# A change to a kernel

A Trainium2 kernel in Tile for eight cores. Each change is traced through the code before it is run; then its result is given, and at the end why.

## The inputs

From the reference program:

~~~python
D_MODEL = 2048
BATCH = 1
SEQ = 256
DEPTH = 1
DEC_BATCH = 1
DEC_SEQ = 256
PAST_LEN = 128
D_MIX = D_MODEL
W_RG = D_MIX // 2
RG_BLOCKS = 4
RG_BS = W_RG // RG_BLOCKS
RG_C = 8.0
CONV_W = 4
CONV_LEFT = 2
GLA_HEADS = 4
GLA_DV = (D_MIX - W_RG) // GLA_HEADS
GLA_DK = GLA_DV // 2
GK_RANK = 16
GATE_NORM = 16.0
CHUNK = 64
D_FF = 4 * D_MODEL
EPS = 1e-6
QK_W = GLA_HEADS * GLA_DK
V_W = GLA_HEADS * GLA_DV
P_IN = 2 * W_RG + 2 * QK_W + 2 * V_W + 2 * GK_RANK
kernel_name = 'hymba_style_rglru_gla_encoder'
_drawn_inputs = setup_float32
def setup_float32(seed: int = 0) -> dict:
    key = jax.random.key(0)
    ks = jax.random.split(key, 32)
    f32 = jnp.float32
    def nrm(k, shape, scale):
        return scale * jax.random.normal(k, shape, f32)
    def gain(k, n):
        return 1.0 + 0.05 * jax.random.normal(k, (DEPTH, n), f32)
    def lam(k):
        u = jax.random.uniform(k, (DEPTH, W_RG), f32, 0.9, 0.999)
        sg = u ** (1.0 / RG_C)
        return jnp.log(sg) - jnp.log1p(-sg)
    return {
        'x_prompt': jax.random.normal(ks[0], (BATCH, SEQ, D_MODEL), f32),
        'x_sample': jax.random.normal(ks[1], (DEC_BATCH, DEC_SEQ, D_MODEL), f32),
        'norm_mix_pre': gain(ks[2], D_MODEL),
        'w_in': nrm(ks[3], (DEPTH, D_MODEL, P_IN), D_MODEL ** -0.5),
        'rg_conv_w': nrm(ks[4], (DEPTH, CONV_W, W_RG), CONV_W ** -0.5),
        'rg_conv_b': nrm(ks[5], (DEPTH, W_RG), 0.02),
        'rg_a_w_fwd': nrm(ks[6], (DEPTH, RG_BLOCKS, RG_BS, RG_BS), RG_BS ** -0.5),
        'rg_a_b_fwd': nrm(ks[7], (DEPTH, W_RG), 0.02),
        'rg_i_w_fwd': nrm(ks[8], (DEPTH, RG_BLOCKS, RG_BS, RG_BS), RG_BS ** -0.5),
        'rg_i_b_fwd': nrm(ks[9], (DEPTH, W_RG), 0.02),
        'rg_lambda_fwd': lam(ks[10]),
        'rg_a_w_bwd': nrm(ks[11], (DEPTH, RG_BLOCKS, RG_BS, RG_BS), RG_BS ** -0.5),
        'rg_a_b_bwd': nrm(ks[12], (DEPTH, W_RG), 0.02),
        'rg_i_w_bwd': nrm(ks[13], (DEPTH, RG_BLOCKS, RG_BS, RG_BS), RG_BS ** -0.5),
        'rg_i_b_bwd': nrm(ks[14], (DEPTH, W_RG), 0.02),
        'rg_lambda_bwd': lam(ks[15]),
        'gla_gk_w_fwd': nrm(ks[16], (DEPTH, GK_RANK, QK_W), GK_RANK ** -0.5),
        'gla_gk_b_fwd': nrm(ks[17], (DEPTH, QK_W), 0.1),
        'gla_gk_w_bwd': nrm(ks[18], (DEPTH, GK_RANK, QK_W), GK_RANK ** -0.5),
        'gla_gk_b_bwd': nrm(ks[19], (DEPTH, QK_W), 0.1),
        'gla_norm': gain(ks[20], GLA_DV),
        'w_out': nrm(ks[21], (DEPTH, D_MIX, D_MODEL), D_MIX ** -0.5),
        'norm_mix_post': gain(ks[22], D_MODEL),
        'norm_ffn_pre': gain(ks[23], D_MODEL),
        'w_up': nrm(ks[24], (DEPTH, D_MODEL, D_FF), D_MODEL ** -0.5),
        'w_down': nrm(ks[25], (DEPTH, D_FF, D_MODEL), D_FF ** -0.5),
        'norm_ffn_post': gain(ks[26], D_MODEL),
    }
def setup_float32(seed=0):
    import zlib
    import numpy as np
    out = dict(_drawn_inputs(seed))
    spreads = {}
    factors = {'rg_a_b_fwd': 40.523,
     'rg_i_b_fwd': 23.885,
     'rg_a_b_bwd': 42.371,
     'rg_i_b_bwd': 21.993,
     'gla_gk_b_fwd': 3.536,
     'gla_gk_b_bwd': 3.623}
    for name, (base, spread) in spreads.items():
        noise = np.random.default_rng([zlib.crc32(name.encode()), seed]).standard_normal(out[name].shape)
        drawn = base * np.exp(spread * noise) if base else spread * noise
        out[name] = __import__('jax').numpy.asarray(drawn.astype(out[name].dtype))
    for name, factor in factors.items():
        out[name] = (out[name] * factor).astype(out[name].dtype)
    return out
def setup_inputs():
    return {k: jnp.asarray(v).astype(jnp.bfloat16) for k, v in setup_float32(0).items()}
~~~

## The kernel

This version passes the check below. Parts that the changes do not touch are left out, as marked.

~~~python
import ml_dtypes
import numpy as np
import concourse.bass as bass
from concourse import mybir
F32 = mybir.dt.float32
BF = mybir.dt.bfloat16
ACT = mybir.ActivationFunctionType
OP = mybir.AluOpType
G8 = [list(range(8))]
D = 2048
EPS = 1e-6
NB = ("core_a", "core_b")
ALL = ("core_a", "core_b", "hbm")
def input_shard_spec():
    s = {
        "rg_conv_w": (None, None, NB),
        "rg_conv_b": (None, NB),
        "gla_gk_w_fwd": (None, None, NB),
        "gla_gk_w_bwd": (None, None, NB),
        "gla_gk_b_fwd": (None, NB),
        "gla_gk_b_bwd": (None, NB),
        "w_up": (None, None, ALL),
        "w_down": (None, ALL, None),
    }
    for d in ("fwd", "bwd"):
        s["rg_a_w_" + d] = (None, NB, None, None)
        s["rg_i_w_" + d] = (None, NB, None, None)
        s["rg_a_b_" + d] = (None, NB)
        s["rg_i_b_" + d] = (None, NB)
        s["rg_lambda_" + d] = (None, NB)
# ... lines 31 to 41 stand in the diff
    for j in range(128):
        for i in range(128):
            if j // 64 == i // 64:
# ... lines 45 to 59 stand in the diff
    pid = nc.partition_id()
    n256 = (pid // 2) * 256
    n128 = (pid // 2) * 128
    s_id = pid & 1
    xs = [ins["x_prompt"], ins["x_sample"]]
    cm_d = nc.inline_tensor(_consts(), name="c_cm")
    ET = mybir.EngineType
    with tc.sbuf_pool(name="sb", bufs=1) as pool, tc.sbuf_pool(name="wk", bufs=2) as wk, \
            tc.psum_pool(name="pm", bufs=5) as pm, tc.psum_pool(name="pt", bufs=2) as pt, \
            tc.psum_pool(name="ps", bufs=1) as ps, \
            tc.manual_schedule(engines={ET.PE, ET.Activation, ET.DVE, ET.Pool, ET.SP}):
        def sb(shape, dt, name, tag=None):
            return pool.tile(shape, dt, name=name, tag=tag or name)
        def mm_tile():
            return pm.tile([128, 512], F32, name="mm")
        prm_r = [sb([12, 128], BF, "prm_r%d" % i) for i in range(2)]
        r0 = 0
        prm_ops = []
        def prow_load(ap, n):
            nonlocal r0
            prm_ops.append((r0, n, ap))
            r0 += n
            return r0 - n
        def rows(nm):
            return ins[nm][0].rearrange("(m c) -> m c", c=128)
        i_cw = prow_load(ins["rg_conv_w"][0].rearrange("j (m c) -> (j m) c", c=128), 8)
        i_cb = prow_load(rows("rg_conv_b"), 2)
        i_gkb, i_ab, i_lam = [], [], []
        for d in ("fwd", "bwd"):
            i_gkb.append(prow_load(rows("gla_gk_b_" + d), 1))
        for d in ("fwd", "bwd"):
            i_ab.append(prow_load(rows("rg_a_b_" + d), 2))
            prow_load(rows("rg_i_b_" + d), 2)
        for d in ("fwd", "bwd"):
            i_lam.append(prow_load(rows("rg_lambda_" + d), 2))
# ... lines 95 to 103 stand in the diff
        P.dma_start(out=prow[:], in_=ins["norm_mix_pre"][0].rearrange("(r c) -> r c", c=128))
        P.dma_start(out=gkw[0:16, 0, :], in_=ins["gla_gk_w_fwd"][0])
        P.dma_start(out=gkw[16:32, 1, :], in_=ins["gla_gk_w_bwd"][0])
        for i, (a, n, ap) in enumerate(prm_ops):
            (S if i < 3 else P).dma_start(out=prm_r[a // 12][a % 12:a % 12 + n, :], in_=ap)
        rgw = [sb([128, 2, 256], BF, "rgw%d" % i) for i in range(4)]
        def load_rgw(i):
            nm = "rg_%s_w_%s" % (("a", "i")[i % 2], ("fwd", "bwd")[i // 2])
            Q.dma_start(out=rgw[i][:], in_=ins[nm][0, 0].rearrange("(k p) c -> p k c", p=128))
        x_sb = sb([128, 2, D], BF, "x_sb")
        w_in = ins["w_in"][0].rearrange("(k p) c -> p k c", p=128)
        def load_x(s):
            for a in range(2):
                Q.dma_start(out=x_sb[:, a, :], in_=xs[s][0, a * 128:(a + 1) * 128, :], cond=(s_id == s))
        def win(off, n, name, eng=Q):
            t = sb([128, 16, n], BF, name)
            eng.dma_start(out=t[:], in_=w_in[:, :, off])
            return t
        load_x(0)
        load_x(1)
        w_lr = win(bass.ds(5120, 32), 32, "w_lr", S)
        w_rx = win(bass.ds(n256, 256), 256, "w_rx", S)
# ... lines 126 to 134 stand in the diff
            load_rgw(i)
        w_gt = win(bass.ds(n256 + 1024, 256), 256, "w_gt")
        Q.dma_start(out=w_qk[:, 1], in_=w_in[:, :, bass.ds(n128 + 2560, 128)])
# ... lines 138 to 144 stand in the diff
                        in_=xs[s][0, bass.ds(pid * 32, 32), :].rearrange("(h t) (j f) -> (t j) h f", h=2, j=4))
        w_o = sb([128, 4, D], BF, "w_o")
        wod = ins["w_out"][0]
        for h in range(2):
            Q.dma_start(out=w_o[:, 2 * h:2 * h + 2, :],
                        in_=wod[bass.ds(n256 + 1024 * h, 256), :].rearrange("(k p) c -> p k c", p=128))
        w_u = sb([128, 16, 1024], BF, "w_u")
        wud = ins["w_up"][0].rearrange("(k p) c -> p k c", p=128)
        def load_wu(eng, c):
            eng.dma_start(out=w_u[:, :, c * 256:(c + 1) * 256], in_=wud[:, :, c * 256:(c + 1) * 256])
        for c in range(2):
            load_wu(Q, c)
        epsb = sb([128, 1], F32, "epsb")
        V.memset(epsb[:], EPS)
        oneb = sb([128, 1], F32, "oneb")
        V.memset(oneb[:], 16.0 + 2.0 ** -19)
        dum = sb([128, 1], F32, "dum")
        S.activation(dum[:], epsb[:], ACT.Abs_reciprocal_sqrt)
        onesf = sb([128, 128], F32, "onesf")
        V.memset(onesf[:], 1.0)
        onesb = sb([128, 128], BF, "onesb")
        V.memset(onesb[:], 1.0)
        ones1 = sb([128, 256], F32, "ones1")
        V.memset(ones1[:], 1.0)
        PC = sb([128, 2, 257], F32, "PC")
        V.memset(PC[:, :, 0:1], 0.0)
        xp = sb([128, 2, 259], BF, "xp")
        V.memset(xp[:, :, 0:2], 0.0)
        V.memset(xp[:, :, 258:259], 0.0)
        identf = sb([128, 128], F32, "identf")
        V.tensor_copy(identf[:], ident)
        wpT = sb([128, 16], F32, "wpT")
        t0 = ps.tile([128, 16], BF, name="small")
        T.transpose(t0[:], prow[:], ident[0:16, 0:16])
        V.tensor_copy(wpT[:], t0[:])
        xT = sb([128, 16, 256], BF, "xT")
        ss = sb([128, 2], F32, "ss")
        tps = [pm.tile([128, 4, 2, 128], BF, name="mm") for _ in range(4)]
        for a in range(2):
            for g in range(4):
                for k in range(4):
                    kk = g * 4 + k
                    T.transpose(tps[g][:, k, a, :], x_sb[:, a, kk * 128:(kk + 1) * 128], ident)
                V.tensor_tensor(xT[:, g * 4:g * 4 + 4, a * 128:(a + 1) * 128], tps[g][:, :, a, :],
                                wpT[:, g * 4:g * 4 + 4].unsqueeze(2).to_broadcast([128, 4, 128]), OP.mult)
            junk = wk.tile([128, D], BF, name="part")
            S.activation(junk[:], x_sb[:, a, :], ACT.Square, accum_out=ss[:, a:a + 1])
        rt = sb([128, 2], F32, "rt")
        S.activation(rt[:], ss[:], ACT.Abs_reciprocal_sqrt, bias=epsb[:], scale=1.0 / D)
        S.activation(dum[:], epsb[:], ACT.Exp)
        def proj(w, m0, m, ps_out):
            for k in range(16):
                T.matmul(ps_out, w[:, k, m0:m0 + m], xT[:, k, :], start=(k == 0), stop=(k == 15))
        def half(m):
            return slice(m * 256, (m + 1) * 256)
        pl = pt.tile([32, 256], F32, name="tp")
        proj(w_lr, 0, 32, pl[:])
        prm = sb([128, 24], F32, "prm")
        def prm_load(i):
            t1 = ps.tile([128, 12], BF, name="small")
            T.transpose(t1[:], prm_r[i][:], ident[0:12, 0:12])
            V.tensor_copy(prm[:, i * 12:i * 12 + 12], t1[:])
        prm_load(0)
        cdg = sb([128, 8, 128], BF, "cdg")
        for i in range(8):
            V.tensor_scalar(cdg[:, i, :], ident, prm[:, i_cw + i:i_cw + i + 1], None, OP.mult)
        px = mm_tile()
        proj(w_rx, 0, 128, px[:, half(0)])
        dg = sb([128, 2, 128], F32, "dg")
        rbp = ps.tile([128, 256], F32, name="small")
        for a in range(2):
            V.tensor_scalar(dg[:, a, :], identf[:], rt[:, a:a + 1], None, OP.mult)
            T.matmul(rbp[:, a * 128:(a + 1) * 128], onesf[:], dg[:, a, :], start=True, stop=True)
        rb = sb([128, 256], F32, "rb")
        V.tensor_copy(rb[:], rbp[:])
        lrT = sb([32, 256], BF, "lrT")
        V.tensor_tensor(lrT[:], pl[:], rb[0:32, :], OP.mult)
        proj(w_rx, 128, 128, px[:, half(1)])
        V.tensor_tensor(xp[:, :, 2:258], px[:].rearrange("p (m t) -> p m t", m=2),
                        rb[:].unsqueeze(1).to_broadcast([128, 2, 256]), OP.mult)
# ... lines 225 to 227 left out
        pg = mm_tile()
        for d in range(2):
            T.matmul(pg[:, half(d)], gkw[:, d, :], lrT[:], start=True, stop=True)
        yb = sb([128, 516], F32, "yb")
        ya = sb([128, 516], F32, "ya")
        for d in range(2):
            V.tensor_scalar(yb[:, half(d)], pg[:, half(d)], prm[:, i_gkb[d]:i_gkb[d] + 1], None, OP.add)
        V.tensor_copy(yb[:, 512:516], prm[:, i_lam[0]:i_lam[0] + 4])
        S.activation(ya[:], yb[:], ACT.Abs)
        S.activation(ya[:], ya[:], ACT.Exp, scale=-1.0)
        S.activation(ya[:], ya[:], ACT.Ln, bias=1.0)
        S.activation(dum[:], epsb[:], ACT.Exp)
        pq = mm_tile()
        proj(w_q, 0, 128, pq[:, 0:256])
        pc = mm_tile()
        xc = sb([128, 2, 256], BF, "xc")
        for m in range(2):
            for j in range(4):
                T.matmul(pc[:, half(m)], cdg[:, j * 2 + m, :], xp[:, m, j:j + 256], start=(j == 0), stop=(j == 3))
        qk = sb([128, 2, 256], F32, "qk")
        V.scalar_tensor_tensor(qk[:, 0, :], pq[:, 0:256], 128 ** -0.5, rb[:], OP.mult, OP.mult)
        for m in range(2):
            V.tensor_scalar(xc[:, m, :], pc[:, half(m)], prm[:, i_cb + m:i_cb + m + 1], None, OP.add)
        V.scalar_tensor_tensor(yb[:], yb[:], 0.0, ya[:], OP.min, OP.subtract)
        hc = sb([128, 4], F32, "hc")
        V.tensor_scalar(hc[:], yb[:, 512:516], 4.0, None, OP.mult)
        for d in range(2):
            V.tensor_tensor_scan(PC[:, d, 1:257], ones1[:], yb[:, half(d)], 0.0, OP.mult, OP.add)
        Rr = sb([128, 2, 2, 128], F32, "Rr")
        refs = PC[:, :, 64:193:128].unsqueeze(3).to_broadcast([128, 2, 2, 128])
        P.tensor_tensor(Rr[:, 0], PC[:, 0, 1:257].rearrange("p (b t) -> p b t", b=2), refs[:, 0], OP.subtract)
        P.tensor_tensor(Rr[:, 1], refs[:, 1], PC[:, 1, 0:256].rearrange("p (b t) -> p b t", b=2), OP.subtract)
        cx = sb([128, 2, 2], F32, "cx")
        V.tensor_tensor(cx[:], PC[:, :, 128:193:64], PC[:, :, 64:129:64], OP.subtract)
        gz = sb([128, 2, 256], BF, "gz")
        gw = sb([128, 2, 256], BF, "gw")
        pgt0 = mm_tile()
        proj(w_gt, 0, 128, pgt0[:, 0:256])
        V.scalar_tensor_tensor(gz[:, 0, :], pgt0[:, 0:256], -1.0, rb[:], OP.mult, OP.mult)
        rg_all = sb([128, 12, 256], F32, "rg_all")
        a_t, rs_t, ix_t = rg_all[:, 0:4], rg_all[:, 4:8], rg_all[:, 8:12]
        ths = []
        th_all = sb([128, 4, 2, 256], F32, "th_all", tag="hall0")
        for c in range(4):
            d, m = c // 2, c % 2
            pr = mm_tile()
            th = th_all[:, c]
            for g in range(2):
                for k in range(2):
                    T.matmul(pr[:, half(g)], rgw[d * 2 + g][:, k, m * 128:(m + 1) * 128], xc[:, k, :],
                             start=(k == 0), stop=(k == 1))
            for g in range(2):
                S.activation(th[:, g, :], pr[:, half(g)], ACT.Tanh, scale=0.5,
                             bias=hb_[:, d * 4 + g * 2 + m:d * 4 + g * 2 + m + 1])
            ths.append(th)
            V.scalar_tensor_tensor(ix_t[:, c], th[:, 1, :], 1.0, xc[:, m, :], OP.add, OP.mult)
        for c in range(4):
            S.activation(a_t[:, c], ths[c][:, 0, :], ACT.Exp, scale=hc[:, c:c + 1], bias=hc[:, c:c + 1])
            P.tensor_tensor(rs_t[:, c], a_t[:, c], a_t[:, c], OP.mult)
        pgt1 = mm_tile()
        proj(w_gt, 128, 128, pgt1[:, 0:256])
        V.scalar_tensor_tensor(gz[:, 1, :], pgt1[:, 0:256], -1.0, rb[:], OP.mult, OP.mult)
        V.tensor_tensor(gw[:], gz[:], gz[:], OP.mult)
        V.tensor_scalar(gw[:], gw[:], 0.044715, 1.0, OP.mult, OP.add)
        V.tensor_tensor(gw[:], gw[:], gz[:], OP.mult)
        EF_t = sb([128, 2, 2, 256], F32, "EF", tag="hall0")
        EF = [EF_t[:, i] for i in range(2)]
        FF = [sb([128, 2, 256], BF, "FF%d" % i) for i in range(2)]
        FX = [[sb([128, 128], BF, "FX%d%d" % (i, d)) for d in range(2)] for i in range(2)]
        for i in range(2):
            S.activation(EF[i], Rr[:].rearrange("p d b t -> p d (b t)"), ACT.Exp, scale=(1.0 - 2 * i) / 16)
        S.activation(cx[:], cx[:], ACT.Exp, scale=1.0 / 16)
        def factors(i, eng):
            eng.tensor_tensor(FF[i][:], qk[:, i, :].unsqueeze(1).to_broadcast([128, 2, 256]), EF[i], OP.mult)
            for d in range(2):
                blk = 1 - d if i == 0 else d
                eng.tensor_scalar(FX[i][d][:], FF[i][:, d, blk * 128:blk * 128 + 128], cx[:, d, blk:blk + 1], None, OP.mult)
        factors(0, P)
        S.activation(gw[:], gw[:], ACT.Tanh, scale=-0.7978845608028654)
        sz = sb([128, 2, 256], BF, "sz")
        st = sb([128, 2, 256], BF, "st")
        psgs = []
        for m in range(2):
            psg = mm_tile()
            proj(w_g, m * 128, 128, psg[:, 0:256])
            psgs.append(psg)
        V.tensor_tensor(sz[:, 0, :], psgs[0][:, 0:256], rb[:], OP.mult)
        S.activation(st[:, 0, :], sz[:, 0, :], ACT.Tanh, scale=0.5)
        for c in range(4):
            V.scalar_tensor_tensor(ix_t[:, c], rs_t[:, c], 1.0, ix_t[:, c], OP.subtract, OP.mult)
        V.scalar_tensor_tensor(gw[:], gw[:], 1.0, gz[:], OP.add, OP.mult)
        V.tensor_tensor(sz[:, 1, :], psgs[1][:, 0:256], rb[:], OP.mult)
        S.activation(st[:, 1, :], sz[:, 1, :], ACT.Tanh, scale=0.5)
        S.activation(dum[:], epsb[:], ACT.Abs_reciprocal_sqrt)
# ... lines 322 to 328 stand in the diff
        V.tensor_copy(prm2[:], t2_[:])
        wfT = prm2[:, 0:16]
        gnh = sb([128, 2], F32, "gnh")
        V.tensor_scalar(gnh[:], prm2[:, 16:18], 0.5, None, OP.mult)
        pk = mm_tile()
        proj(w_k, 0, 128, pk[:, 0:256])
        V.scalar_tensor_tensor(st[:], st[:], 1.0, sz[:], OP.add, OP.mult)
        V.tensor_tensor(qk[:, 1, :], pk[:, 0:256], rb[:], OP.mult)
        factors(1, V)
        A = [sb([128, 256], BF, "A%d" % j) for j in range(2)]
        mm = lambda o, l, r: T.matmul(o, l, r, start=True, stop=True)
        def scores(blk):
            qF, kF, qB, kB = [FF[i][:, d, blk * 128:(blk + 1) * 128] for d, i in ((0, 0), (0, 1), (1, 0), (1, 1))]
            pa = pt.tile([128, 192], F32, name="tp")
            mm(pa[:, 64:128], kF, qF[:, 64:128])
            mm(pa[0:64, 0:64], kF[:, 0:64], qF[:, 0:64])
            mm(pa[64:128, 0:64], kB[:, 64:128], qB[:, 0:64])
            mm(pa[0:64, 128:192], kB[:, 0:64], qB[:, 0:64])
            mm(pa[64:128, 128:192], kB[:, 64:128], qB[:, 64:128])
            t2 = wk.tile([128, 64], BF, name="t2")
            dst = A[blk][:, blk * 128:(blk + 1) * 128]
            V.tensor_tensor(dst, pa[:, 0:128], maskX, OP.mult)
            V.tensor_tensor(t2[:], pa[:, 128:192], maskY, OP.mult)
            for h in range(2):
                dq = A[blk][h * 64:h * 64 + 64, blk * 128 + h * 64:blk * 128 + h * 64 + 64]
                V.tensor_tensor(dq, dq, t2[h * 64:h * 64 + 64, :], OP.add)
        vt = sb([128, 2, 256], BF, "vt")
        def vproj(a):
            pv = mm_tile()
            for k in range(16):
                T.matmul(pv[:, 0:256], xT[:, k, a * 128:(a + 1) * 128], w_v[:, k, :], start=(k == 0), stop=(k == 15))
            S.activation(vt[:, a, :], pv[:, 0:256], ACT.Copy, scale=rt[:, a:a + 1])
        us = {}
        def rg_u(d, m):
            c = d * 2 + m
            us[d, m] = wk.tile([128, 256], F32, name="u_", bufs=4)
            P.tensor_tensor(us[d, m][:], ix_t[:, c], rs_t[:, c], OP.mult)
        def rg_scan(m):
            for d in range(2):
                u, a_ = us[d, m], a_t[:, d * 2 + m]
                if d == 0:
                    V.tensor_tensor_scan(u[:], a_, u[:], 0.0, OP.mult, OP.add)
                else:
                    V.tensor_tensor_scan(u[:, ::-1], a_[:, ::-1], u[:, ::-1], 0.0, OP.mult, OP.add)
            hm = wk.tile([128, 256], F32, name="hsum")
            V.tensor_tensor(hm[:], us[0, m][:], us[1, m][:], OP.add)
            return hm
        mixT = sb([128, 4, 2, 8, 16], BF, "mixT")
        def tok(ap):
            return ap.rearrange("p (s h t) -> p s h t", s=8, h=2)
        def mix(i):
            return mixT[:, i, :, :, :].rearrange("p h s t -> p s h t")
        for m in range(2):
# ... lines 382 to 393 stand in the diff
        for d in range(2):
            j, i = (0, 1) if d == 0 else (1, 0)
            pa = mm_tile()
            T.matmul(pa[:, 0:128], FX[1][d][:], FX[0][d][:], start=True, stop=True)
            S.copy(A[j][:, i * 128:(i + 1) * 128], pa[:, 0:128])
        vproj(1)
        V.tensor_tensor(mix(0), tok(hm0[:]), tok(gw[:, 0, :]), OP.mult)
        hm1 = rg_scan(1)
        V.tensor_tensor(mix(1), tok(hm1[:]), tok(gw[:, 1, :]), OP.mult)
        po = mm_tile()
        for m in range(2):
            for j in range(2):
                T.matmul(po[:, half(m)], vt[:, j, m * 128:(m + 1) * 128], A[j][:], start=(j == 0), stop=(j == 1))
        osq = sb([128, 2, 256], BF, "osq")
        S.activation(osq[:], po[:].rearrange("p (m t) -> p m t", m=2), ACT.Square)
        pcsA = [mm_tile() for _ in range(4)]
        def wout(pcs, h, ks, c):
            for k in ks:
                T.matmul(pcs[c][:], mixT[:, k, h, :, :].rearrange("p s t -> p (s t)"),
                         w_o[:, k, c * 512:(c + 1) * 512], start=(k == 0), stop=(k == 3))
        for c in range(4):
            wout(pcsA, 0, (0,), c)
        pss = ps.tile([128, 256], F32, name="small")
        for m in range(2):
            T.matmul(pss[:], onesb[:], osq[:, m, :], start=(m == 0), stop=(m == 1))
        ro = sb([128, 256], F32, "ro")
        S.activation(ro[:], pss[:], ACT.Abs_reciprocal_sqrt, scale=1.0 / 256, bias=epsb[:])
        for c in range(4):
            wout(pcsA, 0, (1,), c)
        og = sb([128, 2, 256], F32, "og")
        for m in range(2):
            V.scalar_tensor_tensor(og[:, m, :], po[:, half(m)], gnh[:, m:m + 1], st[:, m, :], OP.mult, OP.mult)
        for m in range(2):
            V.tensor_tensor(mix(2 + m), tok(og[:, m, :]), tok(ro[:]), OP.mult)
        w_d = [sb([128, 8, 512], BF, "w_d%d" % c, tag=("w_gt", "w_g", "w_v", "xT")[c]) for c in range(4)]
# ... lines 429 to 436 stand in the diff
        def evac(i, out, in_):
            if i % 2:
                S.copy(out, in_)
            else:
                V.tensor_copy(out, in_)
        def a2a(cc, rcv, part, sem):
# ... lines 443 to 448 stand in the diff
            def mid_sel(h, js):
                if h not in pmx:
                    pmx[h] = pt.tile([128, 512], F32, name="tp")
                for j in js:
                    T.matmul(pmx[h][:], ZA[:, 3 - j:131 - j], rcvm_t[:, h, j * 512:(j + 1) * 512],
                             start=(j == 0), stop=(j == 3))
            def finish_mid(h):
                s1 = wk.tile([128, 1], F32, name="s1")
# ... lines 457 to 463 stand in the diff
                r1 = wk.tile([128, 1], F32, name="r1")
                S.activation(r1[:], pst[:], ACT.Abs_reciprocal_sqrt, scale=1.0 / D, bias=epsb[:])
                x1b = wk.tile([128, 512], BF, name="x1b")
                hT = sb([128, 2, 4, 2, 32], BF, "hT%d" % h)
                incs = []
                for qh in range(2):
                    cs = slice(qh * 256, qh * 256 + 256)
                    V.scalar_tensor_tensor(x1b[:, cs], tm[:, cs], r1[:], xres[:, h, cs], OP.mult, OP.add)
                    yield
                    tp = pt.tile([128, 2, 128], BF, name="tp")
                    for q in range(2):
                        T.transpose(tp[:, q, :], x1b[:, qh * 256 + q * 128:qh * 256 + q * 128 + 128], ident)
                    V.tensor_tensor(hT[:, qh].rearrange("p j q s -> p q j s"),
                                    tp[:].rearrange("p q (s j) -> p q j s", j=4),
                                    wfT.rearrange("p (j q) -> p q j", j=4)[:, qh * 2:qh * 2 + 2].unsqueeze(3)
                                    .to_broadcast([128, 2, 4, 32]), OP.mult)
# ... lines 480 to 498 stand in the diff
            for c in range(4):
                wout(pcsA, 0, (2, 3), c)
                evac(c, part[:, c * 512:(c + 1) * 512], pcsA[c][:])
                if c % 2:
                    incA.append(a2a(cc, rcvm_t[:, 0, hal[c // 2]], part[:, hal[c // 2]], sems[c // 2]))
            load_wu(P, 2)
            for i in range(2):
                cc.wait_inc(sems[i], incA[i], acquire=[rcvm_t[:, 0, hal[i]]])
            part = wk.tile([128, D], BF, name="part")
            for c in range(4):
                pcs = mm_tile()
                for k in range(4):
                    T.matmul(pcs[:], mixT[:, k, 1, :, :].rearrange("p s t -> p (s t)"),
                             w_o[:, k, c * 512:(c + 1) * 512], start=(k == 0), stop=(k == 3))
                if c == 3:
                    next(fin0)
                    next(fin0)
                    V.tensor_copy(part[:, 1536:1792], pcs[:, 0:256])
                    S.copy(part[:, 1792:2048], pcs[:, 256:512])
                else:
                    evac(c, part[:, c * 512:(c + 1) * 512], pcs[:])
                if c == 1:
                    mid_sel(0, (0, 1))
                if c == 2:
                    mid_sel(0, (2, 3))
            partB = part
            def up(pu, h, f, qh):
                for i in range(8):
                    k = (i // 2) * 4 + qh * 2 + i % 2
                    T.matmul(pu[:, 0:256], w_u[:, k, f * 128:(f + 1) * 128],
                             hall[h][:, qh, :, i * 32:(i + 1) * 32].rearrange("p r (s t) -> p s r t", s=2),
                             start=(qh == 0 and i == 0), stop=(qh == 1 and i == 7))
            def up_out(pu, h, f):
                rl = wk.tile([128, 256], F32, name="rl")
# ... lines 533 to 540 stand in the diff
            cc.wait_inc(sems[2], incB, acquire=[rcvm_t[:, 1]])
            pus = [mm_tile() for _ in range(4)]
            for f in range(4):
                up(pus[f], 0, f, 0)
            next(fin0, None)
            mid_sel(1, range(4))
            next(fin1)
            for f in range(4):
                up(pus[f], 0, f, 1)
                up_out(pus[f], 0, f)
                if f == 3:
                    for c in range(4):
                        load_wd(P, c)
                if f < 3:
                    next(fin1)
                if f == 2:
                    next(fin1)
            for h in range(2):
                for f in range(4 if h == 0 else 0, 8):
                    pu = mm_tile()
# ... lines 561 to 574 stand in the diff
                last = b == 3
                rcv = rcvd_t[h][:, s]
                waits[b] = []
                for c in range(4):
                    pd = mm_tile()
                    for k in range(8):
                        T.matmul(pd[:], uT[:, k, h, s * 128:(s + 1) * 128], w_d[c][:, k, :],
                                 start=(k == 0), stop=(k == 7))
                    cs = slice(c * 512, (c + 1) * 512)
                    if last and c == 3:
                        V.tensor_copy(part[:, 1536:1792], pd[:, 0:256])
                        S.copy(part[:, 1792:2048], pd[:, 256:512])
                    else:
                        evac(c, part[:, cs], pd[:])
                    if last and c % 2:
# ... lines 590 to 647 stand in the diff
~~~

## The check

Each version is built for the chip and then run in the instruction-level simulator with its race detector on. The run must end, and the outputs must be finite and agree with the reference within bounds. A version can fail by a data race, a semaphore race, a deadlock, NaN or inf, wrong values, a read of memory that it has not written, or a refusal by the build. The simulator fills memory that was never written with NaN and refuses most reads of bytes that still belong to an earlier tile. Tile gives a tile its slot at its first write; tiles of one tag take their slots in the order in which the code first writes them, while other ready work may be reordered; a deadlock over slots is found when the kernel is built.

## Change 1, to the kernel above

~~~diff
--- before.py
+++ after.py
@@ -31,11 +31,11 @@
     return s
 def _consts():
     ident = np.eye(128, dtype=np.float32)
-    z = np.zeros((128, 68), np.float32)
+    z = np.zeros((128, 136), np.float32)
     za = np.zeros((128, 132), np.float32)
     for p in range(128):
         r, t = p // 16, p % 16
-        z[p, t * 4 + 3] = 1
+        z[p, t * 8 + 7] = 1
         za[p, (r % 2) * 64 + t * 4 + 3] = 1
     mx = np.ones((128, 128), np.float32)
     my = np.zeros((128, 64), np.float32)
@@ -45,15 +45,10 @@
                 mx[j, i] = 1.0 if i >= j else 0.0
         for i in range(64):
             my[j, i] = 1.0 if i <= j % 64 else 0.0
-    bs = np.zeros((128, 128), np.float32)
-    for p in range(128):
-        for q in range(128):
-            if p // 4 == q // 4:
-                bs[p, q] = 1
-    eb = np.zeros((128, 128), np.float32)
-    for q in range(128):
-        eb[q % 4, q] = 1
-    return np.concatenate([ident, mx, my, z, za, bs, eb], 1).astype(ml_dtypes.bfloat16)
+    i = np.arange(128)
+    bs4 = (i[:, None] // 4 == i[None, :] // 4).astype(np.float32)
+    bs8 = (i[:, None] // 8 == i[None, :] // 8).astype(np.float32)
+    return np.concatenate([ident, mx, my, z, za, bs4, bs8], 1).astype(ml_dtypes.bfloat16)
 def kernel(tc, ins, outs):
     nc = tc.nc
     V, S, P, T, Q = nc.vector, nc.scalar, nc.gpsimd, nc.tensor, nc.sync
@@ -95,9 +90,9 @@
         assert r0 == 24
         idt = sb([128, 128], BF, "idt")
         P.dma_start(out=idt[:], in_=cm_d[:, 0:128])
-        cmb = sb([128, 776], BF, "cmb")
+        cmb = sb([128, 844], BF, "cmb")
         ident, maskX, maskY = idt[:], cmb[:, 128:256], cmb[:, 256:320]
-        Z, ZA = cmb[:, 320:388], cmb[:, 388:520]
+        Z, ZA = cmb[:, 320:456], cmb[:, 456:588]
         gkw = sb([32, 2, 128], BF, "gkw")
         V.memset(gkw[:], 0.0)
         prow = sb([16, 128], BF, "prow")
@@ -126,9 +121,6 @@
         prow2 = sb([18, 128], BF, "prow2")
         Q.dma_start(out=prow2[0:16, :], in_=rows("norm_ffn_pre"))
         Q.dma_start(out=prow2[16:18, :], in_=rows("gla_norm"))
-        wrow = sb([4, 2, 512], BF, "wrow")
-        for i, nm in enumerate(("norm_mix_post", "norm_ffn_post")):
-            Q.dma_start(out=wrow[:, i, :], in_=ins[nm][0].rearrange("(j f) -> j f", j=4))
         w_qk = sb([128, 2, 16, 128], BF, "w_q")
         Q.dma_start(out=w_qk[:, 0], in_=w_in[:, :, bass.ds(n128 + 2048, 128)])
         for i in range(4):
@@ -138,7 +130,13 @@
         w_q, w_k = w_qk[:, 0], w_qk[:, 1]
         w_g = win(bass.ds(n256 + 4096, 256), 256, "w_g")
         w_v = win(bass.ds(n256 + 3072, 256), 256, "w_v")
-        Q.dma_start(out=cmb[:, 128:776], in_=cm_d[:, 128:776])
+        Q.dma_start(out=cmb[:, 128:844], in_=cm_d[:, 128:844])
+        wpost = sb([128, 512], BF, "wpost")
+        Q.dma_start(out=wpost[:].rearrange("(a j) f -> a j f", j=4),
+                    in_=ins["norm_mix_post"][0].rearrange("(j f) -> j f", j=4).unsqueeze(0).to_broadcast([32, 4, 512]))
+        wfin = sb([128, 256], BF, "wfin")
+        Q.dma_start(out=wfin[:].rearrange("(a j) f -> a j f", j=8),
+                    in_=ins["norm_ffn_post"][0].rearrange("(j f) -> j f", j=8).unsqueeze(0).to_broadcast([16, 8, 256]))
         xres = sb([128, 2, 512], BF, "xres")
         for s in range(2):
             Q.dma_start(out=xres[s * 64:s * 64 + 64, :, :],
@@ -322,7 +320,9 @@
         for m in range(2):
             S.activation(rs_t[:, m::2], rs_t[:, m::2], ACT.Abs_reciprocal_sqrt, scale=-16.0, bias=oneb[:])
         bsum = sb([128, 128], F32, "bsum")
-        V.tensor_copy(bsum[:], cmb[:, 520:648])
+        V.tensor_copy(bsum[:], cmb[:, 588:716])
+        bsum8 = sb([128, 128], F32, "bsum8")
+        V.tensor_copy(bsum8[:], cmb[:, 716:844])
         prm2 = sb([128, 18], F32, "prm2")
         t2_ = ps.tile([128, 18], BF, name="small")
         T.transpose(t2_[:], prow2[:], ident[0:18, 0:18])
@@ -382,12 +382,6 @@
             for d in range(2):
                 rg_u(d, m)
         vproj(0)
-        wbc = sb([128, 2, 512], BF, "wbc")
-        for i in range(2):
-            pw = mm_tile()
-            T.matmul(pw[:], cmb[0:4, 648:776], wrow[:, i, :], start=True, stop=True)
-            S.copy(wbc[:, i, :], pw[:])
-        wpost, wfin = wbc[:, 0, :], wbc[:, 1, :]
         hm0 = rg_scan(0)
         scores(0)
         scores(1)
@@ -429,8 +423,8 @@
         wdd = ins["w_down"][0].rearrange("(k p) c -> p k c", p=128)
         def load_wd(eng, c):
             eng.dma_start(out=w_d[c][:], in_=wdd[:, :, c * 512:(c + 1) * 512])
-        x1 = sb([128, 2, 512], F32, "x1")
-        e2 = sb([128, 2], F32, "e2")
+        x1 = sb([128, 4, 256], F32, "x1")
+        e2 = sb([128, 4], F32, "e2")
         hall = [sb([128, 2, 8, 256], BF, "hall%d" % h, tag=("hall0", "rg_all")[h]) for h in range(2)]
         rcvm_t = sb([128, 2, D], BF, "rcvm", tag="w_q")
         uT = sb([128, 8, 2, 256], BF, "uT", tag="x_sb")
@@ -443,6 +437,10 @@
             return cc.remote_dma_broadcast_einops(rcv, part, remote_sem=sem,
                                                   rearrange="R (S t) f -> S (R t) f", sizes={"t": 16})
         hal = (slice(0, 1024), slice(1024, 2048))
+        def keep_warm(n, rhs):
+            pw = mm_tile()
+            for _ in range(n):
+                T.matmul(pw[:], ident, rhs, start=True, stop=True)
         with tc.collective(replica_groups=G8, shared_outs=[rcvm_t[:], hall[0][:], hall[1][:]], sems=7) as cc:
             sems = list(cc.sems)
             pmx = {}
@@ -457,7 +455,7 @@
                 jk = wk.tile([128, 512], BF, name="jk")
                 S.activation(jk[:], pmx[h][:], ACT.Square, accum_out=s1[:])
                 tm = wk.tile([128, 512], F32, name="tm")
-                V.tensor_tensor(tm[:], pmx[h][:], wpost, OP.mult)
+                V.tensor_tensor(tm[:], pmx[h][:], wpost[:], OP.mult)
                 yield
                 pst = ps.tile([128, 1], F32, name="small")
                 T.matmul(pst[:], bsum[:], s1[:], start=True, stop=True)
@@ -480,19 +478,26 @@
                     incs.append(cc.remote_dma_broadcast_einops(
                         hall[h][:, qh], hT[:, qh].rearrange("p j q s -> p (j q s)"),
                         remote_sem=sems[3 + 2 * h + qh], repeat="R p f -> S p R f"))
-                V.scalar_tensor_tensor(x1[:, h, :], tm[:], r1[:], xres[:, h, :], OP.mult, OP.add)
-                s2 = wk.tile([128, 1], F32, name="s2")
-                S.activation(jk[:], x1[:, h, :], ACT.Square, accum_out=s2[:])
+                x1h = sb([128, 512], F32, "x1h%d" % h, tag=("qk", "Rr")[h])
+                V.scalar_tensor_tensor(x1h[:], tm[:], r1[:], xres[:, h, :], OP.mult, OP.add)
+                for s in range(2):
+                    for c in range(2):
+                        Q.dma_start(out=x1[c::2, h * 2 + s, :], in_=x1h[s * 64:s * 64 + 64, c * 256:(c + 1) * 256])
                 yield
                 for qh in range(2):
                     cc.wait_inc(sems[3 + 2 * h + qh], incs[qh], acquire=[hall[h][:, qh]])
                 yield
-                pst2 = ps.tile([128, 1], F32, name="small")
-                T.matmul(pst2[:], bsum[:], s2[:], start=True, stop=True)
-                ms = wk.tile([128, 1], F32, name="ms")
+            def stat_mid():
+                s2 = wk.tile([128, 4], F32, name="s2")
+                jk = wk.tile([128, 512], BF, name="jk")
+                for b in range(4):
+                    S.activation(jk[:, 0:256], x1[:, b, :], ACT.Square, accum_out=s2[:, b:b + 1])
+                pst2 = ps.tile([128, 4], F32, name="small")
+                T.matmul(pst2[:], bsum8[:], s2[:], start=True, stop=True)
+                ms = wk.tile([128, 4], F32, name="ms")
                 V.tensor_scalar(ms[:], pst2[:], 1.0 / D, EPS, OP.mult, OP.add)
                 V.tensor_tensor(ms[:], ms[:], ms[:], OP.mult)
-                V.tensor_scalar(e2[:, h:h + 1], ms[:], EPS, None, OP.mult)
+                V.tensor_scalar(e2[:], ms[:], EPS, None, OP.mult)
             fin0 = finish_mid(0)
             part = wk.tile([128, D], BF, name="part")
             incA = []
@@ -533,8 +538,11 @@
                 S.activation(rl, pu[:, 0:256], ACT.Relu)
                 V.tensor_tensor(uT[:, f, h, :], rl, rl, OP.mult)
             fin1 = finish_mid(1)
-            for _ in range(2):
-                next(fin0)
+            keep_warm(3, w_o[:, 0, 0:512])
+            next(fin0)
+            keep_warm(3, w_o[:, 0, 0:512])
+            next(fin0)
+            keep_warm(5, w_o[:, 0, 0:512])
             incB = a2a(cc, rcvm_t[:, 1], partB[:], sems[2])
             next(fin0)
             load_wu(P, 3)
@@ -561,14 +569,15 @@
                     up(pu, h, f, 0)
                     up(pu, h, f, 1)
                     up_out(pu, h, f)
-                    if h == 0 and f == 4:
-                        next(fin1, None)
+                    if h == 1 and f == 5:
+                        stat_mid()
         rcvd_t = [sb([128, 2, D], BF, "rcvd%d" % h, tag=("w_rx", "w_q")[h]) for h in range(2)]
-        yall_t = sb([128, 8192], BF, "yall", tag="w_o")
-        with tc.collective(replica_groups=G8, shared_outs=[rcvd_t[0][:], rcvd_t[1][:], yall_t[:]], sems=10) as cc:
+        yall = sb([128, 4, 8, 256], BF, "yall", tag="w_o")
+        with tc.collective(replica_groups=G8, shared_outs=[rcvd_t[0][:], rcvd_t[1][:], yall[:]], sems=10) as cc:
             sems = list(cc.sems)
             waits = {}
             pfs = {}
+            outd = [outs[i][0].rearrange("(r h t) (j f) -> h (t j) r f", h=2, t=16, j=8) for i in range(2)]
             def down(h, s, hooks):
                 part = wk.tile([128, D], BF, name="part")
                 b = h * 2 + s
@@ -590,58 +599,67 @@
                         sem = sems[3 + c // 2]
                         waits[b].append((sem, a2a(cc, rcv[:, hal[c // 2]], part[:, hal[c // 2]], sem), rcv[:, hal[c // 2]]))
                     elif c == 3:
-                        waits[b].append((sems[b], a2a(cc, rcv, part[:], sems[b]), rcv))
-                    if c in hooks:
-                        hooks[c]()
-            def arrive(b):
+                        rv = rcv.rearrange("p (r f) -> p r f", r=8)
+                        waits[b].append((sems[b], cc.remote_dma_broadcast_einops(
+                            rv, part[:], remote_sem=sems[b],
+                            rearrange="R (S t) (j f) -> S (t j) R f", sizes={"t": 16, "j": 8}), rcv))
+                    for fn in hooks.get(c, ()):
+                        fn()
+            def reduce_(b):
                 for sem, n_, ap in waits[b]:
                     cc.wait_inc(sem, n_, acquire=[ap])
-            def rows_of(s):
-                return slice(s * 64, s * 64 + 64)
-            def sel(h, s):
-                rw = rows_of(s)
-                pf = pt.tile([128, 512], F32, name="tp")
-                arrive(h * 2 + s)
-                for j in range(4):
-                    T.matmul(pf[rw, :], Z[:, 3 - j:67 - j], rcvd_t[h][:, s, j * 512:(j + 1) * 512],
-                             start=(j == 0), stop=(j == 3))
+                rcv = rcvd_t[b // 2][:, b % 2]
+                if b == 3:
+                    pf = pt.tile([128, 256], F32, name="tp")
+                    for j in range(8):
+                        T.matmul(pf[:], Z[:, 7 - j:135 - j], rcv[:, j * 256:(j + 1) * 256], start=(j == 0), stop=(j == 7))
+                    f_ = pf[:]
+                else:
+                    ta, tb = [wk.tile([128, 512], F32, name="tm") for _ in range(2)]
+                    V.tensor_tensor(ta[:], rcv[:, 0:512], rcv[:, 512:1024], OP.add)
+                    V.tensor_tensor(tb[:], rcv[:, 1024:1536], rcv[:, 1536:2048], OP.add)
+                    V.tensor_tensor(ta[:], ta[:], tb[:], OP.add)
+                    fs = wk.tile([128, 256], F32, name="rl")
+                    V.tensor_tensor(fs[:], ta[:, 0:256], ta[:, 256:512], OP.add)
+                    f_ = fs[:]
                 s1 = wk.tile([128, 1], F32, name="s1")
                 jk = wk.tile([128, 512], BF, name="jk")
-                S.activation(jk[rw, :], pf[rw, :], ACT.Square, accum_out=s1[rw, :])
-                tm = wk.tile([128, 512], F32, name="tm")
-                V.tensor_tensor(tm[rw, :], pf[rw, :], wfin[rw, :], OP.mult)
-                pfs[h, s] = s1, tm
-            def norm(h, s):
-                rw = rows_of(s)
-                s1, tm = pfs[h, s]
+                S.activation(jk[:, 0:256], f_, ACT.Square, accum_out=s1[:])
+                tmf = wk.tile([128, 256], F32, name="tmf")
+                V.tensor_tensor(tmf[:], f_, wfin[:], OP.mult)
+                pfs[b] = s1, tmf
+            def norm(b):
+                s1, tmf = pfs[b]
                 pst = ps.tile([128, 1], F32, name="small")
-                T.matmul(pst[rw, :], bsum[rw, rw], s1[rw, :], start=True, stop=True)
+                T.matmul(pst[:], bsum8[:], s1[:], start=True, stop=True)
                 r1 = wk.tile([128, 1], F32, name="r1")
-                S.activation(r1[rw, :], pst[rw, :], ACT.Abs_reciprocal_sqrt, scale=1.0 / D, bias=e2[rw, h:h + 1])
-                y = wk.tile([128, 512], BF, name="y")
-                pfs[h, s] = []
-                n_ = 2 if (h, s) == (1, 1) else 1
+                S.activation(r1[:], pst[:], ACT.Abs_reciprocal_sqrt, scale=1.0 / D, bias=e2[:, b:b + 1])
+                y = wk.tile([128, 256], BF, name="y")
+                V.scalar_tensor_tensor(y[:], tmf[:], r1[:], x1[:, b, :], OP.mult, OP.add)
+                pfs[b] = y
+            def send(b):
+                y = pfs[b]
+                n_ = 2 if b == 3 else 1
+                pfs[b] = []
                 for i in range(n_):
-                    cs = slice(i * 512 // n_, (i + 1) * 512 // n_)
-                    V.scalar_tensor_tensor(y[rw, cs], tm[rw, cs], r1[rw, :], x1[rw, h, cs], OP.mult, OP.add)
-                    sem = sems[5 + h * 2 + s + i]
-                    dst = yall_t[rw, h * 4096:h * 4096 + 4096].rearrange(
-                        "p (i r f) -> p i r f", i=n_, r=8)[:, i]
-                    pfs[h, s].append((sem, cc.remote_dma_broadcast_einops(dst, y[rw, cs], remote_sem=sem,
-                                                                          repeat="R p f -> S p R f"), dst, cs))
-            def store(h, s):
-                for sem, n_, dst, cs in pfs[h, s]:
+                    rw = slice(i * 128 // n_, (i + 1) * 128 // n_)
+                    dst = yall[rw, b]
+                    pfs[b].append((sems[5 + b + i], cc.remote_dma_broadcast_einops(
+                        dst, y[rw, :], remote_sem=sems[5 + b + i], repeat="R p f -> S p R f"), dst, rw))
+            def store(b):
+                for sem, n_, dst, rw in pfs[b]:
                     cc.wait_inc(sem, n_, acquire=[dst])
-                    Q.dma_start(out=outs[s][0].rearrange("(r h t) (j f) -> h (t j) r f", h=2, t=16, j=4)[h][:, :, cs], in_=dst)
-            def hooks(h, s):
-                return {1: lambda: sel(h, s), 2: lambda: norm(h, s)}
+                    Q.dma_start(out=outd[b % 2][b // 2][rw], in_=dst)
+            L = lambda fn, b: (lambda: fn(b))
             down(0, 0, {})
-            down(0, 1, hooks(0, 0))
-            store(0, 0)
-            down(1, 0, hooks(0, 1))
-            store(0, 1)
-            down(1, 1, hooks(1, 0))
-            store(1, 0)
-            sel(1, 1)
-            norm(1, 1)
-            store(1, 1)
+            down(0, 1, {1: [L(reduce_, 0)], 2: [L(norm, 0)]})
+            send(0)
+            down(1, 0, {1: [L(reduce_, 1), L(store, 0)], 2: [L(norm, 1)]})
+            send(1)
+            down(1, 1, {1: [L(reduce_, 2), L(store, 1)], 2: [L(norm, 2), L(send, 2)]})
+            store(2)
+            keep_warm(7, w_d[0][:, 0, :])
+            reduce_(3)
+            norm(3)
+            send(3)
+            store(3)
~~~

### Trace

1. Hunks in order.
- `_consts`: Z becomes 136 wide with `z[p, t*8+7]`; `bs4`, `bs8` replace `bs`, `eb`.
- `cmb` becomes 844 wide; the Z and ZA slices move.
- `wrow`, the two `pw` matmuls and `wbc` go. `wpost` [128,512] and `wfin` [128,256] are filled by broadcast DMAs on `Q`.
- `bsum8` is added.
- `x1` becomes [128,4,256] and `e2` [128,4].
- `keep_warm` writes unread `mm` tiles.
- `finish_mid` writes `x1h` (tags `qk`, `Rr`) and scatters it by `Q` into `x1`; `stat_mid` replaces its tail.
- The last collective: `yall` is [128,4,8,256], blocks 0 to 2 use a new remote rearrangement and DVE sums, block 3 uses Z; `send` is split from `norm`.

2. Constant columns. 128+128+64 = 320, Z to 456, ZA to 588, bs4 to 716, bs8 to 844. The slices `320:456`, `456:588`, `588:716`, `716:844` agree, and the DMA fills `128:844`. `cmb[:, 0:128]` stays unwritten, but `ident` is `idt[:]`. The only reader of the old 648:776 was the removed matmul. Closed.

3. `wpost`. Destination `wpost[:].rearrange("(a j) f -> a j f", j=4)` has dims [4 rows,32], [1 row,4], [1,512]; the source repeats 4 rows 32 times. Values: partition 4a+j receives weight row j, which matches the mid layout `s*64+t*4+j`. `wfin` gives partition 8a+j row j of 256, matching `t*8+j`. Suspicion: does j step partitions in a later dim? The Trainium skill's DMA page warns that an SBUF side whose non-leading dim steps whole partitions builds but mis-addresses on the chip, the partition coming from dim 0 alone. Here a and j are adjacent and fold into one uniform partition dim of 128, unlike that page's `(k p) f -> p k f`, where order changes; but the zero-step source does not fold with them. Whether the builder sends the destination as one partition walk is not printed. The logical access covers exactly the 128 rows of the tile. This stays open as a risk.

4. `x1` scatter. `x1[c::2, h*2+s, :]` takes `x1h[s*64:s*64+64, c*256:(c+1)*256]`. Row t*4+j goes to 2(t*4+j)+c = t*8+(2j+c), holding features (2j+c)*256 onward. For t=0, j=0, c=1: partition 1, features 256:512. For t=15, j=3, c=1: partition 127, features 1792:2048. Right. The partition step is in dim 0, and DMA moves F32 to F32, so no cast is asked of HWDGE. Both values of c cover all 128 rows, and h and s cover all four blocks before `stat_mid`. Closed.

5. Tags of `x1h`. `qk` is 2*256 F32 = 2 KiB and `Rr` is 2*2*128 F32 = 2 KiB; `x1h` is 2 KiB. The last reader of `qk` is `factors(1, V)` and of `Rr` the `EF` activations, both issued before `finish_mid`. No tile waits on something that follows it. Closed.

6. Generator counts. `finish_mid` yields five times: after `tm`, at each of two qh, after the scatter, after the waits. `fin0`: two at c==3, two between `keep_warm` calls, one after `incB`; the fifth passes the hall[0] waits. The later `next(fin0, None)` ends it. `fin1`: one after `mid_sel(1)`, one each at f=0 and f=1, two at f=2, five in all, so hall[1] is acquired before `up(pu, 1, ...)`. The dropped `next(fin1, None)` only ran the removed tail. Closed.

7. `stat_mid` runs at h==1, f==5, which occurs since h=1 runs f from 0 to 7. All eight scatter DMAs are traced before it. `accum_out=s2[:, b:b+1]` fills four columns; `bsum8` sums the eight partitions of a token. `e2[:, b]` = EPS*(mean+EPS)^2, as before per block, and is written before `norm(0)`. Closed.

8. `keep_warm`. Operands are `ident` BF and a 512-column BF row; the output is one bank. `pm` has 5 slots, and the tiles live there are `pcs` already being evacuated on V and S, neither of which waits on `pw`. The four `pus` come later. `yall` shares tag `w_o`, but the `w_o` reads precede its first write. `w_d[0]` at the tail is loaded and not overwritten. PSUM: 5+2+1 = 8 banks, unchanged. Closed.

9. Block exchange, b=0 to 2. `"R (S t) (j f) -> S (t j) R f"` with t=16, j=8: 128 = 8*16 rows, 2048 = 8*256, destination `rv` [128,8,256]. Receiver S gets partition t*8+j, slot R. Uniform partitions t*8+j again require the library to split the destination partition; its code is not printed. The sum: `ta` holds slots {0+2, 1+3}, `tb` {4+6, 5+7}; after the add, `ta[:, 0:256]+ta[:, 256:512]` is all eight. Bf16 inputs are summed into F32. All operands start at partition 0, so the two-input quadrant rule of the skill's Vector page is met.

10. Block 3 keeps `a2a`: partition r*16+t. `Z[:, 7-j:135-j]` puts the one at column t*8+7-(7-j) = t*8+j; at j=0 the slice ends at 135, inside 136. Eight matmuls with start at j==0 and stop at j==7 form one group in `pf`. Values match step 9. Closed.

11. Semaphores. Receipts use sems 0, 1, 2 and, for block 3, 3 and 4; sends use 5+b+i: 5, 6, 7, then 8 and 9. Ten distinct indices, each with one send and one wait per core. Deadlock? `reduce_(0)` waits in `down(0,1)` after every core issued `down(0,0)`; `store(0)` waits in `down(1,0)` after `send(0)`; `store(2)` follows `send(2)`, and `store(3)` follows `send(3)`. Every send precedes its wait in the same program, with no cycle across cores. Closed.

12. Slots in the tail. `tm` has two slots for `ta`, `tb`; the previous pair is consumed before the next `reduce_`. `y` has two: y2 needs y0's send, issued a whole `down` earlier. `fs` shares `rl` at equal size. SBUF: about 4 KiB removed in `wbc` and `wrow`, 1 KiB less in `y`; about 4.1 KiB added in `wpost`, `wfin`, `bsum8`, `tmf` and `cmb`. It shrinks slightly. Closed.

13. Store. `(r h t) (j f) -> h (t j) r f` with j=8: t stride 2048 = 8*256, so (t j) is one stride of 256; `[rw]` then takes 64 or 128 rows. `yall[rw, b]` is [64 or 128, 8, 256], equal shapes, with s = b%2 and h = b//2. `repeat="R p f -> S p R f"` fits that. Closed.

14. Weighing. No printed line gives a race, cycle, unwritten read or wrong index. The riskiest new accesses are the `wpost`/`wfin` destinations and the remote `(t j)` partitions; their logical rows are exact, one uniform walk of all 128, which is the line in favour. The chip warning leaves some weight on wrong values or a refusal. The forecast is a pass.

Verdict before the run: it passes the check (chance of passing: 72 in 100).

### Result

The version read memory that it had not written, or went out of bounds.

~~~text
concourse.bass_interp.WorkerFailure: Worker process crashed during simulation: 1 (exit code 1), 2 (exit code 1), 3 (exit code 1), 4 (exit code 1), 5 (exit code 1), 6 (exit code 1), 7 (exit code 1), 8 (exit code 1)
Worker 1 raised ValueError: wpost_169: access pattern [[2048, 32], [1, 2048]] at element offset 0, with 2-byte elements, spans bytes [0, 4096) of each partition, counted from the tensor's first byte there, but the tensor's bytes there are [0, 1024). On trn2 a run past the end does not wrap into the next partition: it lands on whatever is allocated after the tensor in the same one. Keep the access inside the tensor, or allocate one tensor that covers the whole range
(The other workers' errors are in this exception's `raised`, and on stderr.)
~~~

## Trying a fix

The message refuses the destination of the `wpost` load. Step 3 suspected it but left it open. `wpost[:].rearrange("(a j) f -> a j f", j=4)` keeps `a` in dim 0: step 4*512 = 2048 elements, count 32. `j` and `f` fold into [1, 2048], which is 4096 bytes in a partition, while a row of 512 BF elements has 1024. The change's broadcast DMA set this off. The `wfin` load repeats the slip: 8*256 = 2048 elements, count 16, against rows of 256. Each load has to take its partitions from dim 0 alone. One DMA per `j` into `wpost[j::4, :]` and `wfin[j::8, :]` does that and leaves the values and readers unchanged; restoring the `wbc` matmuls would undo the change.

~~~diff
--- before.py
+++ after.py
@@ -133,9 +133,11 @@
         Q.dma_start(out=cmb[:, 128:844], in_=cm_d[:, 128:844])
         wpost = sb([128, 512], BF, "wpost")
-        Q.dma_start(out=wpost[:].rearrange("(a j) f -> a j f", j=4),
-                    in_=ins["norm_mix_post"][0].rearrange("(j f) -> j f", j=4).unsqueeze(0).to_broadcast([32, 4, 512]))
+        for j in range(4):
+            Q.dma_start(out=wpost[j::4, :],
+                        in_=ins["norm_mix_post"][0, j * 512:(j + 1) * 512].unsqueeze(0).to_broadcast([32, 512]))
         wfin = sb([128, 256], BF, "wfin")
-        Q.dma_start(out=wfin[:].rearrange("(a j) f -> a j f", j=8),
-                    in_=ins["norm_ffn_post"][0].rearrange("(j f) -> j f", j=8).unsqueeze(0).to_broadcast([16, 8, 256]))
+        for j in range(8):
+            Q.dma_start(out=wfin[j::8, :],
+                        in_=ins["norm_ffn_post"][0, j * 256:(j + 1) * 256].unsqueeze(0).to_broadcast([16, 256]))
         xres = sb([128, 2, 512], BF, "xres")
         for s in range(2):
~~~

Each destination now steps 4 or 8 rows in dim 0 and stays inside 512 or 256 elements of its row. The 4 times 32 and 8 times 16 rows cover all 128 partitions. No space is added; two DMAs become twelve on `Q`. The main risk is hidden behind this fault: the remote `S (t j) R f` destination, whose partition is split across `t` and `j`. A pass is more likely than not. Chance of passing: 72 in 100.

The patched version passed the check.

The run confirms that the `wpost` and `wfin` loads as patched pass, with the remote `S (t j) R f` destination kept unchanged; the patched version was not run on a chip. It cures the fault and takes back no part of the change. It gives up only the single DMA per weight: two loads become twelve on `Q`. No run tested the `wfin` half alone, but its printed shape breaks the same rule. Restoring the `wbc` matmuls would have undone only that part of the change, not all of it.

## Why change 1 failed

The rule that decides the case is in the Trainium skill's DMA page: the SBUF side takes its partition from dim 0 alone, and a later step stays in that partition's row. Before the change these lines were protected because `wrow` was loaded with its four rows in dim 0 and a matmul spread them over the partitions.

A chip would write wrong bytes: that page reports such accesses, measured on trn2, as landing in whatever is allocated after the tensor. Partitions 4a+1 to 4a+3 of `wpost` would also go unwritten.

The trace in hindsight. Step 3 had the right place and cited the right rule, then argued it away and left it open only as a risk. It said "a and j are adjacent and fold into one uniform partition dim of 128", and treated the page's `(k p) f -> p k f` as different because "order changes". The rule concerns any non-leading dim that steps whole partitions, and j steps one row. The same step noted that the zero-step source does not fold, yet it called the builder's handling not printed; the printed shapes suffice. Its lines that partition 4a+j receives weight row j, and that partition 8a+j of `wfin` does, are therefore false: only partitions 4a and 8a are addressed.

Step 14 repeats the error by taking the "exact" logical rows as "the line in favour", and its claim that no printed line gives a wrong index is false for the `wpost` and `wfin` destinations. Step 9's doubt about the remote `(t j)` was not a fault that any run showed: the patched version keeps those lines.

Step 11 is loosely argued. `cc.wait_inc` by default holds no engine; later accesses to the buffers in `acquire=` wait. Its conclusion of no cycle was not contradicted.

To carry over. When a DMA's SBUF side splits the partition axis by `rearrange`, check that only dim 0 of the resulting access pattern steps partitions. A later dim that steps whole rows runs on along the same partition, past the tile's row, even where the logical rows are in order; that page exempts only a destination walked through a DGE shape register.
